# A change to a kernel

A Trainium2 kernel in Tile. Each change is traced through the code before it is run; then its result is given, and at the end why.

## The inputs

From the reference program:

~~~python
D_MODEL = 2048
BATCH = 1
SEQ = 256
DEPTH = 1
CHUNK = 64
Q_BLOCK = 128
D_PLE = 256
EPS = 1e-6
POOL_WIDTH = D_MODEL // 2
POOL_WINDOWS = (2, 4, 8, 16)
POOL_GROUPS = len(POOL_WINDOWS)
POOL_GROUP_WIDTH = POOL_WIDTH // POOL_GROUPS
V_HEAD = 128
MLA_HEADS = (D_MODEL // 2) // V_HEAD
MLA_WIDTH = MLA_HEADS * V_HEAD
QK_NOPE = 128
QK_ROPE = 64
QK_HEAD = QK_NOPE + QK_ROPE
Q_LORA = 512
KV_LORA = 512
ROPE_THETA = 10000.0
MIX_WIDTH = POOL_WIDTH + MLA_WIDTH
IN_COLS = POOL_WIDTH + Q_LORA + KV_LORA + QK_ROPE
PEER_HEADS = 8
PEER_NKEYS = 128
PEER_EXPERTS = PEER_NKEYS * PEER_NKEYS
PEER_DKEY = 256
PEER_HALF = PEER_DKEY // 2
PEER_TOPK = 16
PEER_TOK_BLOCK = 128
N_ATT_HEADS = 8
HEAD_DIM = 128
ATT_WIDTH = N_ATT_HEADS * HEAD_DIM
MOBA_BLOCK = 256
MOBA_TOPK = 3
Q_CHUNK = 128
N_SGU_GROUPS = 8
SGU_GROUP_DIM = 128
SGU_WIDTH = N_SGU_GROUPS * SGU_GROUP_DIM
SGU_CHUNK = 128
IN_WIDTH = 4 * ATT_WIDTH + 3 * SGU_WIDTH + 2 * D_MODEL
NEG_INF = -1e30
def setup_inputs(seed=0):
    out = dict(first_inputs(seed))
    for name, value in second_inputs(seed + 1).items():
        if name != "x":
            out[name + "_2"] = value
    return out
def setup_inputs(seed=0):
    import zlib
    import numpy as np
    out = dict(_drawn_inputs(seed))
    spreads = {}
    factors = {'mix_norm_gain': 3.028,
     'q_lat_gain': 8.0,
     'kv_lat_gain': 6.671,
     'q_norm_gain': 8.0,
     'k_norm_gain': 7.377,
     'ple_norm_gain': 193.078,
     'norm_g_2': 8.0,
     'q_norm_g_2': 34.932,
     'k_norm_g_2': 90.876,
     'sgu_norm_g_2': 24.292,
     'b_spatial_2': 9.861,
     'ffn_norm_gain': 4.114}
    for name, (base, spread) in spreads.items():
        noise = np.random.default_rng([zlib.crc32(name.encode()), seed]).standard_normal(out[name].shape)
        drawn = base * np.exp(spread * noise) if base else spread * noise
        out[name] = __import__('jax').numpy.asarray(drawn.astype(out[name].dtype))
    for name, factor in factors.items():
        out[name] = (out[name] * factor).astype(out[name].dtype)
    return out
~~~

## The kernel

This version passes the check below. Parts that the changes do not touch are left out, as marked.

~~~python
import math
from contextlib import ExitStack
import numpy as np
import concourse.bass as bass
import concourse.tile as tile
from concourse import mybir
from concourse._compat import with_exitstack
from concourse.masks import make_identity
F32 = mybir.dt.float32
F32R = mybir.dt.float32r
BF16 = mybir.dt.bfloat16
I32 = mybir.dt.int32
U32 = mybir.dt.uint32
AF = mybir.ActivationFunctionType
OP = mybir.AluOpType
AX = mybir.AxisListType.X
EPS = 1e-6
GC1 = math.sqrt(2.0 / math.pi)
GC3 = GC1 * 0.044715
NEG = -3.0e38
FH = 64
class Background:
    def __init__(self):
        self.gens, self.credit = [], 0.0
    def add(self, g):
        self.gens.append(g)
    def one(self):
        if not self.gens:
            return 0.0
        try:
            c = next(self.gens[0])
            return 1.0 if c is None else c
        except StopIteration:
            self.gens.pop(0)
            return 0.0
    def run(self, budget):
        self.credit = min(self.credit, 0.0) + budget
        while self.credit > 0 and self.gens:
            self.credit -= self.one()
    def drain(self):
        while self.gens:
            self.one()
        self.credit = 0.0
class Stream:
    def __init__(self):
        self.steps, self.ip, self.im = [], 0, 0
    def prep(self):
        while self.ip < len(self.steps) and self.ip <= self.im + self.steps[self.ip].la:
            self.steps[self.ip].prep()
            self.ip += 1
    def adv(self, n, bg=None, budget=1.0):
        for _ in range(n):
            self.prep()
            self.steps[self.im].mm()
            self.im += 1
            if bg is not None:
                bg.run(budget)
def pipelined(stages, n, cost):
    for i in range(n + len(stages) - 1):
        for s in reversed(range(len(stages))):
            if 0 <= i - s < n:
                stages[s](i - s)
        yield cost
@with_exitstack
def tile_kernel(ctx: ExitStack, tc: tile.TileContext, A, out, dbg=None):
    nc = tc.nc
    V, S, T, G, SP = nc.vector, nc.scalar, nc.tensor, nc.gpsimd, nc.sync
    PS = bass.MemoryType.PSUM
    dbg = dbg or {}
    const = ctx.enter_context(tc.tile_pool(name="const", bufs=1))
    wp = ctx.enter_context(tc.tile_pool(name="wp", bufs=1))
    xp = ctx.enter_context(tc.tile_pool(name="xp", bufs=1))
    psp = ctx.enter_context(tc.tile_pool(name="psp", bufs=4, space=PS))
    ctx.enter_context(tc.manual_schedule())
    def raw_tile():
        return wp.tile([128, 2048], F32, tag="raw", name="raw", bufs=3)
    def wh_tile():
        return wp.tile([128, 512], F32R, tag="wh", name="wh", bufs=8)
    def wl_tile():
        return wp.tile([128, 512], F32R, tag="wl", name="wl", bufs=8)
    def bank(tag):
        return psp.tile([128, 512], F32, tag=tag, name=tag)
    def dump(name, ap):
        if name in dbg:
            SP.dma_start(dbg[name], ap)
    def split(hi, lo, src):
        S.activation(hi, src, AF.Copy)
        V.tensor_tensor(lo, src, hi.bitcast(F32), op=OP.subtract)
    def split_scaled(hi, lo, src, col):
        S.activation(hi, src, AF.Copy, scale=col)
        V.scalar_tensor_tensor(lo, src, col, hi.bitcast(F32), op0=OP.mult, op1=OP.subtract)
    def rsqrt(y, m, n):
        ti = const.tile([128, 16], I32, tag="rs_i", name="rs_i", bufs=2)
        b = const.tile([128, 16], F32, tag="rs_b", name="rs_b", bufs=2)
        ti, b = ti[:, :n], b[:, :n]
        V.tensor_scalar(ti, m.bitcast(I32), 1, None, op0=OP.logical_shift_right)
        V.tensor_scalar(y.bitcast(I32), ti, -1.0, 1597463007.0, op0=OP.mult, op1=OP.add)
        for _ in range(3):
            V.scalar_tensor_tensor(b, y, -0.5, m, op0=OP.mult, op1=OP.mult)
            V.tensor_tensor(b, b, y, op=OP.mult)
            V.scalar_tensor_tensor(y, b, 1.5, y, op0=OP.add, op1=OP.mult)
    def rms_r(y, ssq, n, inv):
        m = const.tile([128, 16], F32, tag="rs_m", name="rs_m", bufs=2)[:, :n]
        V.tensor_scalar(m, ssq, inv, EPS, op0=OP.mult, op1=OP.add)
        rsqrt(y, m, n)
    h = const.tile([128, 2, 2048], F32, name="h")
    ident = const.tile([128, 128], F32, name="ident")
    make_identity(nc, ident)
    gc = const.tile([128, 92], F32, name="gc")
    gst = const.tile([16, 128], F32, name="gst")
# ... lines 111 to 114 left out
    pt = bank("ms")
# ... lines 116 to 118 left out
    def gains_gen():
        g2t = const.tile([76, 128], F32, name="gst2")
# ... lines 121 to 137 left out
        for _ in range(6):
            yield 1.5
        pt = bank("ms")
        T.transpose(pt[:, :76], g2t, ident[:76, :76])
        S.activation(gc[:, 16:92], pt[:, :76], AF.Copy)
        yield 0.3
    def gcol(name, k=0):
        return gc[:, cols[name] + k:cols[name] + k + 1]
    def bcast(ap, n):
        return bass.AP(tensor=ap.tensor, offset=ap.offset, ap=[[0, 128], [1, n]])
    junk = const.tile([128, 512], BF16, name="junk")
    strm = Stream()
    bg = Background()
    class GStep:
        def __init__(self, g, k):
            self.g, self.k = g, k
            self.la = 2 if len(g.chunks) < 3 else 1
        def prep(self):
            g, k = self.g, self.k
            if k % g.kper == 0:
                n = min(g.kper, g.nk - k)
                raw = raw_tile()[:, :n * g.ncols].rearrange("p (k c) -> p k c", k=n)
                src = g.W[(g.k0 + k) * 128:(g.k0 + k + n) * 128, g.col0:g.col0 + g.ncols]
                SP.dma_start(raw, src.rearrange("(k p) c -> p k c", p=128))
                g.raw = raw
            raw = g.raw[:, k % g.kper, :]
            self.w = []
            for c0, sz in g.chunks:
                hi, lo = wh_tile()[:, :sz], wl_tile()[:, :sz]
                split(hi, lo, raw[:, c0:c0 + sz])
                self.w.append((hi, lo))
        def mm(self):
            g, k = self.g, self.k
            if k == 0:
                g.acc = [[bank(g.tags[c]) for c in range(len(g.chunks))] for tb in range(2)]
            first, last = k == 0, k == g.nk - 1
            for tb in range(2):
# ... lines 175 to 189 left out
    C1024 = [(0, 512), (512, 512)]
    def gemm(W, nk, col0, chunks, lhs, evac, k0=0, kper=2, tags=("acc", "acc", "ms"), after=None):
        g = Group()
        g.W, g.nk, g.col0, g.chunks, g.lhs, g.evac, g.k0, g.kper, g.tags, g.after = (
            W, nk, col0, chunks, lhs, evac, k0, kper, tags, after)
        g.ncols = sum(s for _, s in chunks)
        for k in range(nk):
            strm.steps.append(GStep(g, k))
    xt = {}
    def new_xt():
        xt["h"] = xp.tile([128, 16, 256], F32R, tag="xh", name="xh")
        xt["l"] = xp.tile([128, 16, 256], F32R, tag="xl", name="xl")
    def lhs_pair(hi, lo):
        return lambda k, tb: (hi()[:, k, tb * 128:(tb + 1) * 128], lo()[:, k, tb * 128:(tb + 1) * 128])
    lhs_x = lhs_pair(lambda: xt["h"], lambda: xt["l"])
    def transposed(src, col, hi, lo, j, n=2):
        pt = bank("ms")
        for kk in range(n):
            for tb in range(2):
                k = n * j + kk
                T.transpose(pt[:, kk * 256 + tb * 128:kk * 256 + (tb + 1) * 128],
                            src[:, tb, k * 128:(k + 1) * 128], ident)
        for kk in range(n):
            k = n * j + kk
            split_scaled(hi[:, k, :], lo[:, k, :], pt[:, kk * 256:(kk + 1) * 256], col(k))
    def xt_gen(gname, j0, j1):
        for j in range(j0, j1):
            transposed(h, lambda k: gcol(gname, k), xt["h"], xt["l"], j)
            yield
    def flat(t):
        return t.rearrange("p a b -> p (a b)")
    def small(name, n):
        return const.tile([128, n], F32, name=name)
    ssp = {n: const.tile([128, 2, 4], F32, name=f"ss_{n}") for n in ("mix", "ffn", "ple", "n2")}
    rr = {n: small(f"r_{n}", 2) for n in ("mix", "ffn", "ple", "n2")}
    def square_part(name, tb, c0):
        S.activation(junk, h[:, tb, c0:c0 + 512], AF.Square, accum_out=ssp[name][:, tb, c0 // 512:c0 // 512 + 1])
    def finish_r(name):
        ss = const.tile([128, 2], F32, tag="ss2", name="ss2", bufs=2)
        V.tensor_reduce(ss, ssp[name], AX, OP.add)
        rms_r(rr[name], ss, 2, 1.0 / 2048)
    p1 = ExitStack()
    mx = p1.enter_context(tc.tile_pool(name="mx", bufs=1))
    def m8(shape, dt=F32, name="m8"):
        return mx.tile(shape, dt, tag="m8", name=name, bufs=7)
    lat = m8([128, 2, 1024], name="lat")
    krope = mx.tile([128, 2, 64], F32, name="krope")
    xpool = m8([128, 2, 1024], name="xpool")
    band = m8([128, 4, 384], name="band")
    r_lat = mx.tile([128, 4], F32, name="r_lat")
    L = {}
    tabs = {n: mx.tile([128, 2, 64], F32, name=n) for n in ("qc", "qs", "kc", "ks")}
    def ev_lat(tb, c0, sz, ps):
        r = rr["mix"][:, tb:tb + 1]
        n = min(sz, 1024 - c0)
        S.activation(lat[:, tb, c0:c0 + n], ps[:, :n], AF.Copy, scale=r)
        if n < sz:
            S.activation(krope[:, tb], ps[:, n:sz], AF.Copy, scale=r)
    def ev_pool(tb, c0, sz, ps):
        S.activation(xpool[:, tb, c0:c0 + sz], ps, AF.Copy, scale=rr["mix"][:, tb:tb + 1])
    def ev_q(i):
        def f(tb, c0, sz, ps):
            S.activation(L["q"][tb].rearrange("p h d -> p (h d)")[:, 768 * i + c0:768 * i + c0 + sz], ps, AF.Copy,
                         scale=r_lat[:, tb:tb + 1])
        return f
    def ev_kv(base):
        def f(tb, c0, sz, ps):
            S.activation(L["kv"][:, tb].rearrange("p h d -> p (h d)")[:, base + c0:base + c0 + sz], ps, AF.Copy,
                         scale=r_lat[:, 2 + tb:3 + tb])
        return f
    def ev_h(base, ss=None):
        def f(tb, c0, sz, ps):
            d = h[:, tb, base + c0:base + c0 + sz]
            V.tensor_tensor(d, ps, d, op=OP.add)
            if ss:
                square_part(ss, tb, base + c0)
        return f
    gemm(A["w_in"][0], 16, 1024, [(0, 384), (384, 352), (736, 352)], lhs_x, ev_lat, kper=1)
    C512 = [(0, 512)]
    def ev_pool_at(base):
        return lambda tb, c0, sz, ps: ev_pool(tb, base + c0, sz, ps)
    gemm(A["w_in"][0], 16, 0, C512, lhs_x, ev_pool_at(0), kper=4)
# ... lines 272 to 289 left out
    def setup_gen():
        rg = mx.tile([128, 2, 64], F32, name="rg")
        G.dma_start(rg[:, 0], bcast(A["q_norm_gain"][0, 128:192], 64))
        G.dma_start(rg[:, 1], bcast(A["k_norm_gain"][0, 128:192], 64))
        posi = mx.tile([128, 2], I32, name="posi")
        G.dma_start(posi, A["positions"][0].rearrange("(b p) -> p b", p=128))
        inv = mx.tile([128, 32], F32, name="inv")
# ... lines 297 to 310 left out
        V.tensor_scalar(ge, dlt, 0.0, None, op0=OP.is_ge)
        V.tensor_scalar(eq, dlt, 0.0, None, op0=OP.is_equal)
# ... lines 313 to 319 left out
        posf = mx.tile([128, 2], F32, name="posf")
        V.tensor_copy(posf, posi)
        ang = mx.tile([128, 2, 32], F32, name="ang")
        for tb in range(2):
            V.tensor_scalar(ang[:, tb], inv, posf[:, tb:tb + 1], None, op0=OP.mult)
        yield 0.5
        MAGIC = 12582912.0
# ... lines 327 to 329 left out
        trig = mx.tile([128, 2, 2, 32], F32, name="trig")
        kk = mx.tile([128, 2, 32], F32, name="kk")
# ... lines 332 to 353 left out
    def mixstat_gen():
        for c in range(4):
            for tb in range(2):
                square_part("mix", tb, c * 512)
                yield 0.5
        finish_r("mix")
        yield 1.5
# ... lines 361 to 370 left out
    ssl = mx.tile([128, 6], F32, name="ssl")
# ... lines 372 to 381 left out
        for tb in range(2):
# ... lines 383 to 388 left out
    for _ in range(16):
# ... lines 390 to 396 left out
    L["kv"] = mx.tile([128, 2, 8, 256], F32, name="kv")
    def pool_gen():
        dT = xp.tile([128, 8, 256], F32, tag="xh", name="dT")
        wpool = L["wpool"]
        yp = xp.tile([128, 2, 8, 256], F32R, tag="xl", name="yp")
# ... lines 402 to 423 left out
    qkr = {n: mx.tile([128, 4, 256], F32, name=n) for n in ("qTr", "kTr")}
    rqk = {n: mx.tile([128, 2, 8], F32, name=n) for n in ("rq", "rk")}
    ssh = mx.tile([128, 2, 8], F32, name="ssh")
    sqp = mx.tile([128, 8, 64], F32, name="sqp")
    def sumsq(src, n):
        for tb in range(2):
            for hd in range(8):
                S.activation(junk[:, :n], src[tb][:, hd, 0:n], AF.Square, accum_out=ssh[:, tb, hd:hd + 1])
            yield 0.5
    def rotate(dst, x, ct, st, tmp):
        n = x.shape[1]
        cb = ct[:, None, :].to_broadcast([128, n, 64])
        sb = st[:, None, :].to_broadcast([128, n, 64])
        V.tensor_tensor(dst, x, cb, op=OP.mult)
        V.tensor_tensor(tmp, x, sb, op=OP.mult)
        V.tensor_tensor(dst[:, :, 0:32], dst[:, :, 0:32], tmp[:, :, 32:64], op=OP.subtract)
        V.tensor_tensor(dst[:, :, 32:64], dst[:, :, 32:64], tmp[:, :, 0:32], op=OP.add)
    def nope_T(dst, src, colname, hd):
        pt = bank("ms")
        for i in range(2):
            for tb in range(2):
                T.transpose(pt[:, i * 256 + tb * 128:i * 256 + (tb + 1) * 128], src[tb][:, hd + i, 0:128], ident)
        S.activation(dst[:, hd:hd + 2, :].rearrange("p a b -> p (a b)"), pt, AF.Copy, scale=gcol(colname))
    def rope_T(dst, rot, j):
        pt = bank("ms")
        for i in range(2):
            for tb in range(2):
                T.transpose(pt[:, i * 256 + tb * 128:i * 256 + (tb + 1) * 128],
                            rot[:, tb, 4 * j + 2 * i:4 * j + 2 * i + 2, :].rearrange("p a b -> p (a b)"), ident)
        V.tensor_copy(dst[:, 2 * j:2 * j + 2, :].rearrange("p a b -> p (a b)"), pt)
# ... lines 454 to 462 left out
        for tb in range(2):
# ... lines 464 to 472 left out
    krot = mx.tile([128, 2, 64], F32, name="krot")
# ... lines 474 to 482 left out
        for tb in range(2):
# ... lines 484 to 486 left out
        for tb in range(2):
# ... lines 488 to 490 left out
        for tb in range(2):
# ... lines 492 to 500 left out
    mask1 = mx.tile([128, 256], F32, name="mask1")
    G.memset(mask1, 0.0)
    G.memset(mask1[0:64, 192:256], -1e30)
    def softmax(pool, s, ps, rcol, mask, n):
        V.scalar_tensor_tensor(s[:, :n], ps, rcol, mask[:, 256 - n:256], op0=OP.mult, op1=OP.add)
        nm = pool.tile([128, 2], F32, tag="nm", name="nm", bufs=6)
        V.tensor_reduce(nm[:, 0:1], s[:, :n], AX, OP.max, negate=True)
        return nm
    def softmax2(s, nm, n):
        S.activation(s[:, :n], s[:, :n], AF.Exp, bias=nm[:, 0:1], accum_out=nm[:, 1:2])
        V.reciprocal(nm[:, 1:2], nm[:, 1:2])
        S.activation(s[:, :n], s[:, :n], AF.Copy, scale=nm[:, 1:2])
    def probs_T(pool, s0, s1):
        pt = bank("ms")
        T.transpose(pt[:, 0:128], s0[:, 0:128], ident)
        T.transpose(pt[:, 128:256], s1[:, 0:128], ident)
        T.transpose(pt[:, 256:384], s1[:, 128:256], ident)
        pT = pool.tile([128, 384], F32, tag="pT", name="pT", bufs=2)
        S.activation(pT, pt[:, 0:384], AF.Copy)
        return pT
    odone = [0]
    def att_gen():
        rq, kv = rqk["rq"], L["kv"]
        sv, nv, pv = {}, {}, {}
        def scores(hd):
            r, i = 64 * (hd % 2), hd // 2
            ps = bank("ms")
            for tb in range(2):
                n = 128 * (tb + 1)
                o = ps[:, tb * 256:tb * 256 + n]
                T.matmul(o, qkn["qTn"][:, hd, tb * 128:(tb + 1) * 128], qkn["kTn"][:, hd, 0:n], start=True, stop=False)
                T.matmul(o, qkr["qTr"][r:r + 64, i, tb * 128:(tb + 1) * 128], qkr["kTr"][r:r + 64, i, 0:n],
                         start=False, stop=True)
            sv[hd] = [mx.tile([128, 256], F32, tag=f"s{tb}", name=f"s{tb}", bufs=3) for tb in range(2)]
            nv[hd] = [softmax(mx, sv[hd][tb], ps[:, tb * 256:tb * 256 + 128 * (tb + 1)], rq[:, tb, hd:hd + 1], mask1,
                              128 * (tb + 1)) for tb in range(2)]
        def exps(hd):
            for tb in range(2):
                softmax2(sv[hd][tb], nv[hd][tb], 128 * (tb + 1))
        def probs(hd):
            pv[hd] = probs_T(mx, *sv[hd])
        def outs(hd):
            po = bank("ms")
            T.matmul(po[:, 0:256], kv[:, 0, hd, 128:256], pv[hd][:, 0:256], start=True, stop=False)
            T.matmul(po[:, 128:256], kv[:, 1, hd, 128:256], pv[hd][:, 256:384], start=False, stop=True)
            split(ot["h"][:, hd, :], ot["l"][:, hd, :], po[:, 0:256])
            odone[0] = hd + 1
# ... lines 548 to 583 left out
    tk = p2.enter_context(tc.tile_pool(name="tk", bufs=1))
    big = p2.enter_context(tc.tile_pool(name="big", bufs=1))
    PT = big.tile([128, FH, 256], F32, name="PT")
    pq2 = [PT[:, FH - 24 + 8 * i:FH - 16 + 8 * i, :].rearrange("p a b -> p (a b)").rearrange("p (b c) -> p b c", b=2)
           for i in range(2)]
    skT = PT[:, FH - 8:FH, :].rearrange("p a b -> p (a b)").rearrange("p (s n) -> p s n", s=16)
    def t1(dt, name):
        return tk.tile([128, 256], dt, tag="t1", name=name, bufs=5)
    def g2(shape, dt=F32, name="g2"):
        return tk.tile(shape, dt, tag="g2", name=name, bufs=5)
    iota = tk.tile([128, 16], F32, name="iota")
    G.iota(iota, pattern=[[1, 16]], base=0, channel_multiplier=0, allow_small_or_imprecise_dtypes=True)
    r_bc = tk.tile([128, 256], F32, name="r_bc")
    iota8 = tk.tile([128, 128, 8], BF16, name="iota8")
    G.iota(iota8, pattern=[[1, 128], [0, 8]], base=0, channel_multiplier=0, allow_small_or_imprecise_dtypes=True)
    eT = tk.tile([128, 2, 256], BF16, name="eT")
    gT = tk.tile([128, 3, 256], BF16, name="gT")
    vsel2 = [tk.tile([128, 8, 16], F32, name=f"vsel{s}") for s in range(2)]
    i122 = [[tk.tile([128, 8, 16], F32, name=f"i{s}{b}") for s in range(2)] for b in range(2)]
    csel2 = [tk.tile([128, 8, 16], U32, name=f"csel{s}") for s in range(2)]
    esel = [tk.tile([128, 128], F32, name=f"e{s}") for s in range(2)]
    gsel = tk.tile([128, 128], F32, name="gsel")
    PP = {}
    def ev_pq(i):
        def f(tb, c0, sz, ps):
            S.activation(pq2[i][:, tb, c0:c0 + sz], ps, AF.Copy, scale=rr["ffn"][:, tb:tb + 1])
        return f
    for i in range(2):
        gemm(A["w_pq"][0], 16, 1024 * i, C1024, lhs_x, ev_pq(i))
    state = {"fdone": 0, "tdone": 0}
    class UStep:
        def __init__(self, half, f):
            self.half, self.f = half, f
            self.la = 0 if half and not f else 1
        def prep(self):
            e = (self.half * FH + self.f) * 128
            raw = raw_tile()[:, 0:2048]
            SP.dma_start(raw, A["expert_u"][0, e:e + 128, :])
            self.u = []
            for q in range(4):
                pt = bank("ms")
                for i in range(4):
                    k = 4 * q + i
                    T.transpose(pt[:, i * 128:(i + 1) * 128], raw[:, k * 128:(k + 1) * 128], ident)
                hi, lo = wh_tile(), wl_tile()
                split(hi, lo, pt)
                self.u.append((hi, lo))
        def mm(self):
            acc = bank("acc")[:, 0:256]
            for k in range(16):
                hi, lo = self.u[k // 4]
# ... lines 635 to 640 left out
            S.activation(a, acc, AF.Square)
            S.activation(a, a, AF.Copy, scale=GC3, bias=GC1)
            V.tensor_tensor(a, a, acc, op=OP.mult)
            pend.append((self.f, acc, a))
    pend = []
    def u_finish():
        if not pend:
            return
        f, x, a = pend.pop()
        S.activation(a, a, AF.Tanh)
        td = state["tdone"]
        if td:
            V.scalar_tensor_tensor(a[:, :td], a[:, :td], 1.0, x[:, :td], op0=OP.add, op1=OP.mult)
            V.tensor_tensor(PT[:, f, :td], a[:, :td], PT[:, f, :td], op=OP.mult)
        if td < 256:
            V.scalar_tensor_tensor(PT[:, f, td:], a[:, td:], 1.0, x[:, td:], op0=OP.add, op1=OP.mult)
        state["fdone"] = f + 1
    class VStep:
        la = 1
        acc = None
        def __init__(self, half, f):
            self.half, self.f = half, f
        def prep(self):
            e = (self.half * FH + self.f) * 128
            raw = raw_tile()[:, 0:2048]
            SP.dma_start(raw, A["expert_v"][0, e:e + 128, :])
            ph = t1(F32R, "ph")
            pl = t1(F32R, "pl")
            split(ph, pl, PT[:, self.f, :])
            self.p = (ph, pl)
            self.w = []
            for c in range(4):
                hi, lo = wh_tile(), wl_tile()
                split(hi, lo, raw[:, c * 512:(c + 1) * 512])
                self.w.append((hi, lo))
        def mm(self):
            first, last = self.f == 0, self.f == FH - 1
            if first:
                VStep.acc = [[bank("acc" if tb == 0 else "ms") for c in range(4)] for tb in range(2)]
# ... lines 680 to 687 left out
            if last:
                for tb in range(2):
                    for c in range(4):
                        d = h[:, tb, c * 512:(c + 1) * 512]
                        V.tensor_tensor(d, VStep.acc[tb][c], d, op=OP.add)
                        if self.half == 1:
                            square_part("ple", tb, c * 512)
    for half in range(2):
        for f in range(FH):
            strm.steps.append(UStep(half, f))
        for f in range(FH):
            strm.steps.append(VStep(half, f))
    def sk_gen():
        sk = raw_tile().rearrange("p (a b) -> p a b", a=16)
        S.dma_start(sk[:, 0:8], A["sub_k1"][0].rearrange("h n d -> n h d"))
        S.dma_start(sk[:, 8:16], A["sub_k2"][0].rearrange("h n d -> n h d"))
        yield
        yield
        yield
        yield
        for j in range(4):
            pt = bank("ms")
            for i in range(4):
                T.transpose(pt[:, i * 128:(i + 1) * 128], sk[:, 4 * j + i, :], ident)
            V.tensor_copy(skT[:, 4 * j:4 * j + 4, :].rearrange("p a b -> p (a b)"), pt)
            yield
        pt = bank("ms")
        for tb in range(2):
            T.transpose(pt[:, tb * 128:(tb + 1) * 128], rr["ffn"][:, tb:tb + 1].to_broadcast([128, 128]), ident)
        V.tensor_copy(r_bc, pt[:, 0:256])
        yield
    def p_gen():
        pin = g2([128, 2, 256], name="pin")
        S.dma_start(pin, A["p"][0, 0].rearrange("(b p) c -> p b c", p=128))
        PP["h"] = g2([128, 2, 256], F32R, "pph")
        PP["l"] = g2([128, 2, 256], F32R, "ppl")
        yield
        yield
        yield
        pt = bank("ms")
        for kk in range(2):
            for tb in range(2):
                T.transpose(pt[:, kk * 256 + tb * 128:kk * 256 + (tb + 1) * 128],
                            pin[:, tb, kk * 128:(kk + 1) * 128], ident)
        split(flat(PP["h"]), flat(PP["l"]), pt)
        yield
    def scores_gen(grp):
        for h2 in range(2):
            qT = []
            for i in range(2):
                hd = 2 * h2 + i
                pt = bank("ms")
                for side in range(2):
                    for tb in range(2):
                        c0 = hd * 256 + side * 128
                        T.transpose(pt[:, side * 256 + tb * 128:side * 256 + (tb + 1) * 128],
                                    pq2[grp][:, tb, c0:c0 + 128], ident)
                t = g2([128, 2, 256], name="qT")
                S.activation(t.rearrange("p a b -> p (a b)"), pt, AF.Copy)
                qT.append(t)
                yield 0.5
            for tb in range(2):
                ps = bank("ms")
                for i in range(2):
                    for side in range(2):
                        T.matmul(ps[:, (2 * i + side) * 128:(2 * i + side + 1) * 128],
                                 qT[i][:, side, tb * 128:(tb + 1) * 128],
                                 skT[:, side * 8 + 4 * grp + 2 * h2 + i, :], start=True, stop=True)
                s = g2([128, 4, 128], name="sc")
                S.activation(s.rearrange("p a b -> p (a b)"), ps, AF.Copy)
                yield 0.5
                yield from topk_pair(tb, 4 * grp + 2 * h2, s)
    def top16(vals, idx, src, n):
        tmp = g2([128, 256], name="mr")[:, :n]
        V.max(vals[:, 0:8], src)
        V.max_index(idx[:, 0:8], vals[:, 0:8], src)
        V.match_replace(tmp, vals[:, 0:8], src, NEG)
        V.max(vals[:, 8:16], tmp)
        V.max_index(idx[:, 8:16], vals[:, 8:16], tmp)
    def topk_pair(tb, h0, s):
        vsel, i12, csel = vsel2[tb], i122[tb], csel2[tb]
        for i in range(2):
            hd = h0 + i
            v12 = tk.tile([128, 2, 16], F32, tag="v12", name="v12", bufs=2)
            ix = tk.tile([128, 2, 16], U32, tag="ix", name="ix", bufs=2)
# ... lines 773 to 781 left out
    def topk_gen(tb):
        vsel, i12, csel = vsel2[tb], i122[tb], csel2[tb]
        ci = csel.rearrange("p a b -> p (a b)")
        rc = tk.tile([128, 128], U32, tag="rc", name="rc", bufs=2)
        rf = tk.tile([128, 8, 16], F32, tag="rf", name="rf", bufs=2)
        for side in range(2):
            if side == 0:
                V.tensor_scalar(rc, ci, 4, None, op0=OP.logical_shift_right)
            else:
                V.tensor_scalar(rc, ci, 15, None, op0=OP.bitwise_and)
            V.tensor_copy(rf.rearrange("p a b -> p (a b)"), rc)
            for h2 in range(4):
                oh = g2([128, 2, 16, 16], name="oh")
                hs = slice(2 * h2, 2 * h2 + 2)
                V.tensor_tensor(oh, rf[:, hs][:, :, :, None].to_broadcast([128, 2, 16, 16]),
                                iota[:, None, None, :].to_broadcast([128, 2, 16, 16]), op=OP.is_equal)
                V.tensor_tensor(oh, oh, i12[side][:, hs][:, :, None, :].to_broadcast([128, 2, 16, 16]), op=OP.mult)
                V.tensor_reduce(esel[side][:, 32 * h2:32 * h2 + 32].rearrange("p (a b) -> p a b", a=2), oh, AX, OP.add)
                yield 1.9
        g3 = gsel.rearrange("p (a b) -> p a b", a=8)
        V.tensor_tensor(g3, vsel, vsel[:, :, 0:1].to_broadcast([128, 8, 16]), op=OP.subtract)
        S.activation(gsel, gsel, AF.Exp)
        sm = tk.tile([128, 8], F32, tag="sm", name="sm", bufs=2)
        V.tensor_reduce(sm, g3, AX, OP.add)
        V.reciprocal(sm, sm)
        V.scalar_tensor_tensor(g3, g3, 0.5, sm[:, :, None].to_broadcast([128, 8, 16]), op0=OP.mult, op1=OP.mult)
        yield
        pt = bank("ms")
        for i, src in enumerate((esel[0], esel[1], gsel)):
            T.transpose(pt[:, i * 128:(i + 1) * 128], src, ident)
        tt = slice(tb * 128, (tb + 1) * 128)
        S.activation(eT[:, :, tt], pt[:, 0:256].rearrange("p (a b) -> p a b", a=2), AF.Copy)
        S.activation(gT[:, 0, tt], pt[:, 256:384], AF.Copy)
        rest = t1(F32, "rest")
        V.tensor_tensor(rest[:, 0:128], pt[:, 256:384], gT[:, 0, tt], op=OP.subtract)
        V.tensor_copy(gT[:, 1, tt], rest[:, 0:128])
        V.tensor_tensor(gT[:, 2, tt], rest[:, 0:128], gT[:, 1, tt], op=OP.subtract)
        dump(f"e1_{tb}", esel[0])
        dump(f"e2_{tb}", esel[1])
        dump(f"g_{tb}", gsel)
        yield
    def gate_gen(half):
        if half:
            V.tensor_scalar(eT[:, 0, :], eT[:, 0, :], -float(FH), None, op0=OP.add)
        def one_hots(b):
            t = slice(8 * b, 8 * b + 8)
            o2 = g2([128, 128, 8], BF16, "o2")
            o1 = tk.tile([128, FH, 8], BF16, tag="o1", name="o1", bufs=1)
            o3 = tk.tile([128, 3, FH, 8], BF16, tag="o3", name="o3", bufs=2)
            V.tensor_tensor(o2, iota8, eT[:, 1:2, t].to_broadcast([128, 128, 8]), op=OP.is_equal)
            V.tensor_tensor(o1, iota8[:, 0:FH], eT[:, 0:1, t].to_broadcast([128, FH, 8]), op=OP.is_equal)
            V.tensor_tensor(o3, o1[:, None].to_broadcast([128, 3, FH, 8]),
                            gT[:, :, None, t].to_broadcast([128, 3, FH, 8]), op=OP.mult)
            return o2, o3
        def products(oh):
            acc = bank("acc")
            o2, o3 = oh
            for j in range(8):
                for i in range(3):
                    T.matmul(acc[:, j * FH:(j + 1) * FH], o2[:, :, j], o3[:, i, :, j], start=(i == 0), stop=(i == 2))
            return acc
        def place(b, acc):
            fd = state["fdone"]
            av = acc.rearrange("p (t f) -> p f t", f=FH)
            tt = slice(8 * b, 8 * b + 8)
            if fd:
                V.tensor_tensor(PT[:, 0:fd, tt], av[:, 0:fd], PT[:, 0:fd, tt], op=OP.mult)
            if fd < FH:
                S.activation(PT[:, fd:FH, tt], av[:, fd:FH], AF.Copy)
            state["tdone"] = 8 * b + 8
        oh = one_hots(0)
        acc = None
        yield
        for b in range(32):
            if acc is not None:
                place(b - 1, acc)
            acc = products(oh)
            if b < 31:
                oh = one_hots(b + 1)
            yield 3.2
        place(31, acc)
        yield
    def xs_gen():
        for k in range(16):
            x = t1(F32, "xs")
            V.tensor_tensor(x, xt["h"][:, k, :].bitcast(F32), xt["l"][:, k, :].bitcast(F32), op=OP.add)
            V.tensor_tensor(x, x, r_bc, op=OP.mult)
            split(xt["h"][:, k, :], xt["l"][:, k, :], x)
            yield 1.0
    for _ in range(3):
        bg.one()
        strm.adv(1)
    bg.add(sk_gen())
    strm.adv(13, bg, 2)
    bg.drain()
    bg.add(scores_gen(0))
    xs = Background()
    xs.add(xs_gen())
    for k in range(16):
        strm.adv(1, bg, 0.7)
        xs.one()
    bg.add(scores_gen(1))
    bg.add(topk_gen(0))
    bg.add(topk_gen(1))
    bg.add(gate_gen(0))
    strm.adv(FH - 1, bg, 3.3)
    bg.drain()
    strm.adv(1)
    u_finish()
    strm.adv(FH)
    state.update(fdone=0, tdone=0)
    bg.add(gate_gen(1))
    bg.add(p_gen())
    strm.adv(FH - 1, bg, 3.3)
    bg.drain()
    strm.adv(1)
    u_finish()
    pp = None
    def ev_pp(tb, c0, sz, ps):
        S.activation(pp[:, tb, c0:c0 + sz], ps, AF.Copy, scale=0.5)
    def ev_gate(base):
        def f(tb, c0, sz, ps):
            t = g2([128, 512], name="gt")
            S.activation(t, ps, AF.Tanh, scale=rhalf[:, tb:tb + 1])
            V.scalar_tensor_tensor(t, t, 1.0, pp[:, tb, c0:c0 + sz], op0=OP.add, op1=OP.mult)
            d = h[:, tb, base + c0:base + c0 + sz]
            V.tensor_tensor(d, d, t, op=OP.add)
            square_part("n2", tb, base + c0)
        return f
    rhalf = small("rhalf", 2)
    lhs_pp = lhs_pair(lambda: PP["h"], lambda: PP["l"])
    for i in range(2):
        gemm(A["w_ple_proj"][0], 2, 1024 * i, C1024, lhs_pp, ev_pp)
        gemm(A["w_ple_gate"][0], 16, 1024 * i, C1024, lhs_x, ev_gate(1024 * i))
    strm.adv(FH)
    dump("h2", h)
    if "stop2" in dbg:
        return
    pp = PT[:, 0:8, :].rearrange("p a b -> p (a b)").rearrange("p (b c) -> p b c", b=2)
    strm.adv(2)
    finish_r("ple")
    V.tensor_scalar(rhalf, rr["ple"], 0.5, None, op0=OP.mult)
    new_xt()
    bg.add(xt_gen("ple", 0, 8))
    bg.one()
    bg.one()
    strm.adv(16, bg)
    bg.drain()
    strm.adv(2)
    x_old = dict(xt)
    xn2 = {}
    strm.adv(16)
    p2.close()
    dump("h3", h)
    new_xt()
    bg.add(xt_gen("n2", 0, 8))
    bg.one()
    bg.one()
    finish_r("n2")
    p3 = ExitStack()
    b8 = p3.enter_context(tc.tile_pool(name="b8", bufs=1))
    r2 = rr["n2"]
    r2h = small("r2h", 2)
    V.tensor_scalar(r2h, r2, 0.5, None, op0=OP.mult)
    def t8(dt=F32):
        return b8.tile([128, 2048], dt, tag="b8", name="b8", bufs=9)
    B = {}
    def nat(n):
        return B[n].rearrange("p (b c) -> p b c", b=2)
    def get(n, tb):
        return B[n].rearrange("p (b h d) -> p b h d", b=2, d=128)[:, tb]
    def ev_plain(n):
        def f(tb, c0, sz, ps):
            if n not in B:
                B[n] = t8()
            S.activation(nat(n)[:, tb, c0:c0 + sz], ps, AF.Copy, scale=r2[:, tb:tb + 1])
        return f
    def ev_tanh(n):
        def f(tb, c0, sz, ps):
            if n not in B:
                B[n] = t8()
            S.activation(nat(n)[:, tb, c0:c0 + sz], ps, AF.Tanh, scale=r2h[:, tb:tb + 1])
        return f
    def gelu_gen(n):
        for tb in range(2):
            for c in range(2):
                x = nat(n)[:, tb, c * 512:(c + 1) * 512]
                a = b8.tile([128, 512], F32, tag="ga2", name="ga2", bufs=3)
                S.activation(a, x, AF.Square)
                V.tensor_scalar(a, a, GC3, GC1, op0=OP.mult, op1=OP.add)
                V.tensor_tensor(a, a, x, op=OP.mult)
                yield
                S.activation(a, a, AF.Tanh)
                V.scalar_tensor_tensor(x, a, 1.0, x, op0=OP.add, op1=OP.mult)
                yield
    def silu_gen(n):
        for tb in range(2):
            for c in range(2):
                x = nat(n)[:, tb, c * 512:(c + 1) * 512]
                a = b8.tile([128, 512], F32, tag="ga2", name="ga2", bufs=3)
                S.activation(a, x, AF.Tanh, scale=0.5)
                V.scalar_tensor_tensor(x, a, 1.0, x, op0=OP.add, op1=OP.mult)
                yield
    ss8 = b8.tile([128, 2, 8], F32, name="ss8")
    rq2 = b8.tile([128, 2, 8], F32, name="rq2")
    rk2 = b8.tile([128, 2, 8], F32, name="rk2")
    rv2 = b8.tile([128, 2, 8], F32, name="rv2")
    def head_ss(n):
        for tb in range(2):
            for c in range(2):
                a = b8.tile([128, 512], F32, tag="ga2", name="ga2", bufs=3)
                S.activation(a, nat(n)[:, tb, c * 512:(c + 1) * 512], AF.Square)
                V.tensor_reduce(ss8[:, tb, 4 * c:4 * c + 4], a.rearrange("p (h d) -> p h d", d=128), AX, OP.add)
    def qstat_gen():
        head_ss("q")
        yield
        rms_r(flat(rq2), flat(ss8), 16, 1.0 / 128)
        V.tensor_scalar(flat(rq2), flat(rq2), 128 ** -0.5, None, op0=OP.mult)
        yield
    def kstat_gen():
        head_ss("k")
        yield
        rms_r(flat(rk2), flat(ss8), 16, 1.0 / 128)
        yield
        for tb in range(2):
            V.tensor_tensor(get("k", tb), get("k", tb), rk2[:, tb][:, :, None].to_broadcast([128, 8, 128]), op=OP.mult)
            yield
    mask2 = b8.tile([128, 256], F32, name="mask2")
# ... lines 1010 to 1012 left out
    sgain = b8.tile([128, 128], F32, name="sgain")
    wsT = b8.tile([128, 8, 128], F32, name="wsT")
    def ws_gen():
        S.dma_start(sgain, bcast(A["sgu_norm_g_2"][0], 128))
        w = b8.tile([128, 8, 128], F32, name="wsn")
        S.dma_start(w, A["w_spatial_2"][0].rearrange("g t s -> t g s"))
        yield
        yield
        yield
        for j in range(2):
            pt = bank("ms")
            for i in range(4):
                T.transpose(pt[:, i * 128:(i + 1) * 128], w[:, 4 * j + i, :], ident)
            d = wsT[:, 4 * j:4 * j + 4, :]
            V.tensor_copy(flat(d), pt)
            G.affine_select(d, d, pattern=[[0, 4], [1, 128]], compare_op=OP.is_ge, fill=0.0, base=0,
                            channel_multiplier=-1)
            yield
    def att2_gen():
        B["att"] = t8()
        for hd in range(8):
# ... lines 1034 to 1037 left out
            qk = b8.tile([128, 2, 256], F32, tag="qk", name="qk", bufs=2)
# ... lines 1039 to 1046 left out
            s = [b8.tile([128, 256], F32, tag=f"s{tb}", name=f"s{tb}", bufs=2) for tb in range(2)]
# ... lines 1048 to 1062 left out
    TT = {}
    def to_T(n, src, scale):
        TT[n + "h"], TT[n + "l"] = t8(F32R), t8(F32R)
        hi, lo = (TT[n + x].rearrange("p (k t) -> p k t", k=8) for x in "hl")
# ... lines 1067 to 1078 left out
    def ya_gen():
        for tb in range(2):
            V.tensor_tensor(nat("att")[:, tb], nat("att")[:, tb], nat("za")[:, tb], op=OP.mult)
            yield
        dump("att", nat("att"))
        yield from to_T("a", "att", 0.5)
    def vnorm_gen():
        head_ss("vb")
        yield
        rms_r(flat(rv2), flat(ss8), 16, 0.25 / 128)
        V.tensor_scalar(flat(rv2), flat(rv2), 0.5, None, op0=OP.mult)
        yield
        for tb in range(2):
            for g in range(8):
                x = get("vb", tb)[:, g, :]
                V.scalar_tensor_tensor(x, x, rv2[:, tb, g:g + 1], sgain, op0=OP.mult, op1=OP.mult)
            yield
    def sgu_gen():
        for tb in range(2):
# ... lines 1098 to 1112 left out
    def on(*gens):
        def f():
            for g in gens:
                bg.add(g())
        return f
    W2 = A["w_in_2"][0]
    for n, i, ev, after in (
        ("q", 0, ev_plain, on(qstat_gen)),
        ("k", 1, ev_plain, on(kstat_gen)),
        ("v", 2, ev_plain, on(att2_gen)),
        ("za", 3, ev_plain, on(lambda: silu_gen("za"))),
        ("vb", 5, ev_plain, on(lambda: gelu_gen("vb"), vnorm_gen, ya_gen)),
# ... lines 1125 to 1132 left out
    def ev_ya(i):
        def f(tb, c0, sz, ps):
            d = nat(f"ga{i}")[:, tb, c0:c0 + sz]
            V.scalar_tensor_tensor(d, d, 1.0, ps, op0=OP.add, op1=OP.mult)
        return f
    def ev_yb(i):
        def f(tb, c0, sz, ps):
            d = nat(f"gb{i}")[:, tb, c0:c0 + sz]
            a = nat(f"ga{i}")[:, tb, c0:c0 + sz]
            V.scalar_tensor_tensor(d, d, 1.0, ps, op0=OP.add, op1=OP.mult)
            V.tensor_tensor(a, a, d, op=OP.add)
        return f
    def pair_T(n):
        return lhs_pair(lambda: TT[n + "h"].rearrange("p (k t) -> p k t", k=8),
                        lambda: TT[n + "l"].rearrange("p (k t) -> p k t", k=8))
    for i in range(2):
        gemm(A["w_proj_a_2"][0], 8, 1024 * i, C1024, pair_T("a"), ev_ya(i))
        gemm(A["w_proj_b_2"][0], 8, 1024 * i, C1024, pair_T("b"), ev_yb(i))
    def ev_out(base):
        def f(tb, c0, sz, ps):
            d = h[:, tb, base + c0:base + c0 + sz]
            V.scalar_tensor_tensor(d, ps, 0.5, d, op0=OP.mult, op1=OP.add)
            SP.dma_start(out[0, tb * 128:(tb + 1) * 128, base + c0:base + c0 + sz], d)
        return f
    for i in range(2):
        gemm(A["w_out_2"][0], 16, 1024 * i, C1024, lhs_x, ev_out(1024 * i))
    strm.adv(8, bg)
    bg.drain()
    bg.add(ws_gen())
    strm.adv(8, bg)
    strm.adv(16 * 10, bg, 1)
    bg.drain()
    if "att" in dbg:
        dump("q2", nat("ga0"))
    mt = {}
    def merged_gen(i, j0, j1):
        for j in range(j0, j1):
            pt = bank("ms")
            for kk in range(2):
                for tb in range(2):
                    k = 2 * j + kk
                    T.transpose(pt[:, kk * 256 + tb * 128:kk * 256 + (tb + 1) * 128],
                                nat(f"ga{i}")[:, tb, k * 128:(k + 1) * 128], ident)
            k0 = 8 * i + 2 * j
            split(flat(xt["h"][:, k0:k0 + 2, :]), flat(xt["l"][:, k0:k0 + 2, :]), pt)
            yield
    strm.adv(16)
    new_xt()
    bg.add(merged_gen(0, 0, 4))
    strm.adv(8, bg)
    bg.drain()
    strm.adv(8)
    bg.add(merged_gen(1, 0, 4))
    bg.run(1)
    strm.adv(8, bg)
    bg.drain()
    strm.adv(24)
    p3.close()
_INS = ['x', 'p', 'positions', 'mix_norm_gain', 'w_in', 'w_pool', 'pool_scale', 'q_lat_gain', 'kv_lat_gain', 'w_uq',
        'w_ukv', 'q_norm_gain', 'k_norm_gain', 'w_out', 'ffn_norm_gain', 'w_pq', 'sub_k1', 'sub_k2', 'expert_u',
        'expert_v', 'ple_norm_gain', 'w_ple_gate', 'w_ple_proj', 'norm_g_2', 'w_in_2', 'q_norm_g_2', 'k_norm_g_2',
        'sgu_norm_g_2', 'w_spatial_2', 'b_spatial_2', 'w_proj_a_2', 'w_proj_b_2', 'w_out_2']
_OUT = (1, 256, 2048)
def kernel(**inputs):
# ... lines 1197 to 1200 left out
    for name in _INS:
        a = np.ascontiguousarray(inputs[name])
        arrays[f"in_{name}_dram"] = a
        aps[name] = nc.dram_tensor(f"in_{name}_dram", a.shape, mybir.dt.from_np(a.dtype), kind="ExternalInput").ap()
    out = nc.dram_tensor("out_0_dram", _OUT, F32, kind="ExternalOutput").ap()
# ... lines 1206 to 1210 left out
~~~

## The check

Each version is built for the chip and then run in the instruction-level simulator with its race detector on. The run must end, and the outputs must be finite and agree with the reference within bounds. A version can fail by a data race, a semaphore race, a deadlock, NaN or inf, wrong values, a read of memory that it has not written, or a refusal by the build. The simulator fills memory that was never written with NaN and refuses most reads of bytes that still belong to an earlier tile. Tile gives a tile its slot at its first write; tiles of one tag take their slots in the order in which the code first writes them, while other ready work may be reordered; a deadlock over slots is found when the kernel is built.

## Change 1, to the kernel above

~~~diff
--- before.py
+++ after.py
@@ -151,7 +151,7 @@
     class GStep:
         def __init__(self, g, k):
             self.g, self.k = g, k
-            self.la = 2 if len(g.chunks) < 3 else 1
+            self.la = 3 if len(g.chunks) < 3 else 1
         def prep(self):
             g, k = self.g, self.k
             if k % g.kper == 0:
@@ -606,7 +606,10 @@
     PP = {}
     def ev_pq(i):
         def f(tb, c0, sz, ps):
-            S.activation(pq2[i][:, tb, c0:c0 + sz], ps, AF.Copy, scale=rr["ffn"][:, tb:tb + 1])
+            if i:
+                S.activation(pq2[i][:, tb, c0:c0 + sz], ps, AF.Copy)
+            else:
+                S.activation(pq2[i][:, tb, c0:c0 + sz], ps, AF.Copy, scale=rr["ffn"][:, tb:tb + 1])
         return f
     for i in range(2):
         gemm(A["w_pq"][0], 16, 1024 * i, C1024, lhs_x, ev_pq(i))
@@ -701,6 +704,10 @@
         sk = raw_tile().rearrange("p (a b) -> p a b", a=16)
         S.dma_start(sk[:, 0:8], A["sub_k1"][0].rearrange("h n d -> n h d"))
         S.dma_start(sk[:, 8:16], A["sub_k2"][0].rearrange("h n d -> n h d"))
+        pt = bank("ms")
+        for tb in range(2):
+            T.transpose(pt[:, tb * 128:(tb + 1) * 128], rr["ffn"][:, tb:tb + 1].to_broadcast([128, 128]), ident)
+        V.tensor_copy(r_bc, pt[:, 0:256])
         yield
         yield
         yield
@@ -711,11 +718,6 @@
                 T.transpose(pt[:, i * 128:(i + 1) * 128], sk[:, 4 * j + i, :], ident)
             V.tensor_copy(skT[:, 4 * j:4 * j + 4, :].rearrange("p a b -> p (a b)"), pt)
             yield
-        pt = bank("ms")
-        for tb in range(2):
-            T.transpose(pt[:, tb * 128:(tb + 1) * 128], rr["ffn"][:, tb:tb + 1].to_broadcast([128, 128]), ident)
-        V.tensor_copy(r_bc, pt[:, 0:256])
-        yield
     def p_gen():
         pin = g2([128, 2, 256], name="pin")
         S.dma_start(pin, A["p"][0, 0].rearrange("(b p) c -> p b c", p=128))
@@ -736,7 +738,7 @@
             qT = []
             for i in range(2):
                 hd = 2 * h2 + i
-                pt = bank("ms")
+                pt = bank("acc")
                 for side in range(2):
                     for tb in range(2):
                         c0 = hd * 256 + side * 128
@@ -747,7 +749,7 @@
                 qT.append(t)
                 yield 0.5
             for tb in range(2):
-                ps = bank("ms")
+                ps = bank("acc")
                 for i in range(2):
                     for side in range(2):
                         T.matmul(ps[:, (2 * i + side) * 128:(2 * i + side + 1) * 128],
@@ -805,8 +807,8 @@
         V.tensor_reduce(sm, g3, AX, OP.add)
         V.reciprocal(sm, sm)
         V.scalar_tensor_tensor(g3, g3, 0.5, sm[:, :, None].to_broadcast([128, 8, 16]), op0=OP.mult, op1=OP.mult)
-        yield
-        pt = bank("ms")
+        yield 4.0
+        pt = bank("acc")
         for i, src in enumerate((esel[0], esel[1], gsel)):
             T.transpose(pt[:, i * 128:(i + 1) * 128], src, ident)
         tt = slice(tb * 128, (tb + 1) * 128)
@@ -851,14 +853,14 @@
             state["tdone"] = 8 * b + 8
         oh = one_hots(0)
         acc = None
-        yield
+        yield 4.0
         for b in range(32):
             if acc is not None:
                 place(b - 1, acc)
             acc = products(oh)
             if b < 31:
                 oh = one_hots(b + 1)
-            yield 3.2
+            yield 2.6
         place(31, acc)
         yield
     def xs_gen():
@@ -868,18 +870,24 @@
             V.tensor_tensor(x, x, r_bc, op=OP.mult)
             split(xt["h"][:, k, :], xt["l"][:, k, :], x)
             yield 1.0
-    for _ in range(3):
+    strm.adv(2)
+    for _ in range(4):
         bg.one()
         strm.adv(1)
     bg.add(sk_gen())
-    strm.adv(13, bg, 2)
-    bg.drain()
-    bg.add(scores_gen(0))
     xs = Background()
     xs.add(xs_gen())
-    for k in range(16):
-        strm.adv(1, bg, 0.7)
+    for k in range(6, 16):
+        bg.one()
+        if k >= 8:
+            xs.one()
+        strm.adv(1)
+    bg.drain()
+    bg.add(scores_gen(0))
+    for k in range(8):
         xs.one()
+        strm.adv(1, bg, 0.5)
+    strm.adv(8, bg, 1.3)
     bg.add(scores_gen(1))
     bg.add(topk_gen(0))
     bg.add(topk_gen(1))
@@ -892,18 +900,20 @@
     state.update(fdone=0, tdone=0)
     bg.add(gate_gen(1))
     bg.add(p_gen())
-    strm.adv(FH - 1, bg, 3.3)
+    strm.adv(FH - 1, bg, 1.6)
     bg.drain()
     strm.adv(1)
     u_finish()
     pp = None
-    def ev_pp(tb, c0, sz, ps):
-        S.activation(pp[:, tb, c0:c0 + sz], ps, AF.Copy, scale=0.5)
+    def ev_pp(base):
+        def f(tb, c0, sz, ps):
+            S.activation(pp[:, tb, base + c0:base + c0 + sz], ps, AF.Copy, scale=0.5)
+        return f
     def ev_gate(base):
         def f(tb, c0, sz, ps):
             t = g2([128, 512], name="gt")
             S.activation(t, ps, AF.Tanh, scale=rhalf[:, tb:tb + 1])
-            V.scalar_tensor_tensor(t, t, 1.0, pp[:, tb, c0:c0 + sz], op0=OP.add, op1=OP.mult)
+            V.scalar_tensor_tensor(t, t, 1.0, pp[:, tb, base + c0:base + c0 + sz], op0=OP.add, op1=OP.mult)
             d = h[:, tb, base + c0:base + c0 + sz]
             V.tensor_tensor(d, d, t, op=OP.add)
             square_part("n2", tb, base + c0)
@@ -911,32 +921,33 @@
     rhalf = small("rhalf", 2)
     lhs_pp = lhs_pair(lambda: PP["h"], lambda: PP["l"])
     for i in range(2):
-        gemm(A["w_ple_proj"][0], 2, 1024 * i, C1024, lhs_pp, ev_pp)
+        gemm(A["w_ple_proj"][0], 2, 1024 * i, C1024, lhs_pp, ev_pp(1024 * i))
+    for i in range(2):
         gemm(A["w_ple_gate"][0], 16, 1024 * i, C1024, lhs_x, ev_gate(1024 * i))
     strm.adv(FH)
     dump("h2", h)
     if "stop2" in dbg:
         return
-    pp = PT[:, 0:8, :].rearrange("p a b -> p (a b)").rearrange("p (b c) -> p b c", b=2)
+    pp = PT[:, 0:16, :].rearrange("p a b -> p (a b)").rearrange("p (b c) -> p b c", b=2)
     strm.adv(2)
     finish_r("ple")
     V.tensor_scalar(rhalf, rr["ple"], 0.5, None, op0=OP.mult)
     new_xt()
     bg.add(xt_gen("ple", 0, 8))
     bg.one()
+    strm.adv(1)
     bg.one()
+    strm.adv(1)
     strm.adv(16, bg)
     bg.drain()
-    strm.adv(2)
-    x_old = dict(xt)
-    xn2 = {}
-    strm.adv(16)
+    bg.add(xt_gen("n2", 0, 8))
+    strm.adv(1)
+    for j in range(4):
+        strm.adv(2)
+        bg.one()
+    strm.adv(7)
     p2.close()
     dump("h3", h)
-    new_xt()
-    bg.add(xt_gen("n2", 0, 8))
-    bg.one()
-    bg.one()
     finish_r("n2")
     p3 = ExitStack()
     b8 = p3.enter_context(tc.tile_pool(name="b8", bufs=1))
@@ -1156,10 +1167,13 @@
         return f
     for i in range(2):
         gemm(A["w_out_2"][0], 16, 1024 * i, C1024, lhs_x, ev_out(1024 * i))
-    strm.adv(8, bg)
+    strm.adv(2)
+    for j in range(4):
+        bg.one()
+        strm.adv(1)
     bg.drain()
     bg.add(ws_gen())
-    strm.adv(8, bg)
+    strm.adv(10, bg)
     strm.adv(16 * 10, bg, 1)
     bg.drain()
     if "att" in dbg:
@@ -1179,12 +1193,13 @@
     strm.adv(16)
     new_xt()
     bg.add(merged_gen(0, 0, 4))
-    strm.adv(8, bg)
+    strm.adv(2)
+    strm.adv(6, bg)
     bg.drain()
     strm.adv(8)
     bg.add(merged_gen(1, 0, 4))
-    bg.run(1)
-    strm.adv(8, bg)
+    strm.adv(2)
+    strm.adv(6, bg)
     bg.drain()
     strm.adv(24)
     p3.close()
~~~

### Trace

1. The hunks, in order.
 - `GStep.la` goes from 2 to 3 for groups of fewer than three chunks: tags `wh`, `wl`, `raw`.
 - `ev_pq(1)` drops the scale `rr["ffn"]`.
 - `sk_gen` writes `r_bc` in its first segment.
 - `scores_gen` (`pt`, `ps`) and the `pt` of `topk_gen` move from PSUM tag `ms` to `acc`.
 - Some yield costs and one budget change.
 - The driver around the `w_pq` gemms is rewritten, so that `xs_gen` runs earlier.
 - `ev_pp` takes a base, `pp` grows to `PT[:, 0:16, :]`, and the ple gemms are reordered.
 - `xt_gen("n2")` now writes the existing `xt` during the second gate gemm.
 - The driver steps around `ws_gen` and `merged_gen` move.

2. `la = 3`: before `mm(im)`, steps im to im+3 are prepared. With `C1024` that is 4 steps × 2 tiles = 8 `wh`, against `bufs=8`. With `C512` it is 4. Does the seam from VStep to GStep overflow? At im = V62 the prepared set is V62 (4), V63 (4), G0 (2) and G1 (2), which is 12 tiles. The extra splits run on ScalarE and VectorE, and wait for the V62 matmuls on TensorE to release slots. `GStep.prep` puts nothing on TensorE, so V62's matmuls stand behind nothing that waits for G0. V62's own operands were split earlier. The wait crosses engines in one direction and resolves.

3. `raw`: with `kper=2` at most three raw tiles are in view, and each is read by splits issued at prep time. While `sk` holds one slot until its four transposes, the other two recycle through ScalarE and VectorE. No cycle there.

4. Scaling of `pq2[1]`: is x scaled before all of gemm 1? Gemm 0 runs `adv(2)`, then 4 steps, then k = 6..15, which is 16. `xs.one()` at k = 8..15 scales x[0..7], whose gemm 0 steps 0..7 are already issued. In gemm 1, loop trips 0..7 scale x[8..15] and then use x[0..7]; steps 8..15 use x[8..15]. So gemm 0 sees only unscaled x and gemm 1 only scaled x, and dropping the scale in `ev_pq(1)` is consistent.

5. `r_bc` before `xs_gen`: `one()` wastes a call on StopIteration, so the number of `xt_gen("ffn")` segments already taken matters. That lies in the omitted lines 548 to 583. With four taken, the four calls finish it, k=6 pops it, k=7 writes `r_bc`, and k=8 reads it. With two taken, `r_bc` would be read unwritten. The printed lines do not decide this, so no finding rests on it.

6. `scores_gen` in `acc`: who holds that tag? `psp` has `bufs=4`, so 4 `acc` and 4 `ms` banks, all 8 of PSUM. The `w_pq` gemms use the default `tags=("acc", "acc", "ms")` with two chunks. At k == 0, `g.acc = [[bank(g.tags[c]) for c in range(len(g.chunks))] for tb in range(2)]` takes 2 × 2 = 4 `acc` banks. They accumulate through k = 15, and `ev_pq` reads them only after that.

7. The first trip of the new loop for gemm 1: `xs.one()`, then `strm.adv(1, bg, 0.5)`. Inside `adv`, `mm()` of step 0 issues first and takes all four `acc` slots (gemm 0's banks are evacuated by then). Then `bg.run(0.5)` has credit 0.5 > 0 and calls `one()`. `bg.drain()` emptied the list just before, so `gens[0]` is `scores_gen(0)`. Its first segment issues `pt = bank("acc")` and four `T.transpose` into it: a fifth live `acc` tile.

8. Can that slot come free? A release needs `ev_pq(1)` to read one of gemm 1's banks, which needs gemm 1's step 15 on TensorE. Steps 1..15 are issued after these transposes on the same engine. If TensorE keeps code order, the transpose waits for an evacuation, the evacuation waits for the step-15 matmul, and that matmul stands behind the transpose. The cycle is closed.

9. Does TensorE keep code order here? The kernel enters `tc.manual_schedule()` and interleaves its work by hand. If ready matmuls could instead be moved ahead of the blocked transpose, gemm 1 would finish first, since it needs nothing from `scores_gen`. The passing code itself speaks for fixed order: `self.la = 0 if half and not f else 1` holds back the one `UStep.prep` whose `ms` transposes would otherwise be issued before V63's matmuls, while the V accumulators hold all eight banks. That special case serves to keep transposes from waiting ahead of the matmuls that free their bank. On the chip, the Trainium skill's TensorE page lets only weight loads be pulled ahead; matmuls stay in program order, and a transpose is a matmul.

10. Before the change, `scores_gen` drew from `ms`, which a two-chunk gemm does not hold, so no such cycle existed. The move of `xs_gen` and the new budgets do not help: even the smallest budget runs one segment after step 0. The trips at budget 1.3 for steps 8..15 only add more such tiles.

11. `topk_gen` and `scores_gen(1)` run in the UStep phase, where a UStep takes one `acc` bank, with its `pend` partner perhaps a second. Four slots leave room there. `place` follows all score reads in the same generator list, so overwriting `pq2` and `skT` in `PT` is ordered by tracked accesses.

12. `pp`: 16 × 256 = 4096 = 2 × 2048 columns, and bases 0 and 1024 cover it. The steps are proj0 2, proj1 1+1, gate0 16, gate1 1+8+7 = 16, in total 36, matching the queue.

13. `xt_gen("n2")` in place: after gate1 steps 0..2, j=0 overwrites x[0..1]; after 0..4, j=1 overwrites x[2..3]; after 0..8, j=3 overwrites x[6..7]. Every overwritten slice has been read. Its source columns 0..1023 of `h` are final after gate0. Later `adv(2)` uses x[0..1], and four `one()` calls fill x[8..15] before step 5. Consistent.

14. `merged_gen`: two steps move ahead of the background work, and totals stay at 8. `w_out_2` step k reads x[k], and part of its driver's gemm count rests on omitted lines; nothing printed conflicts.

15. Weighing: the fault met first is the fifth `acc` tile in step 7, certain as long as TensorE instructions keep code order, which step 9 supports. The open count in step 5 is only possible, and a slot cycle is found at build before any value is read. The forecast is a deadlock over the PSUM `acc` slots.

Verdict before the run: it deadlocks (chance of passing: 12 in 100).

### Result

The version deadlocked.

~~~text
DeadlockException: Deadlock detected!
Tile acc_3383 (needed by I-3384, InstMatmult from kernel.py::745) is waiting for a slot of tag 'acc' (without tag= or offset=, a tile's tag is its name) of pool 'psp' (bufs=4); all of that tag's slots are held by acc_3367, acc_3368, acc_3369, acc_3370.
Tile raw_3581 (needed by I-3582, InstDMACopy from kernel.py::161) is waiting for a slot of tag 'raw' (without tag= or offset=, a tile's tag is its name) of pool 'wp' (bufs=3); all of that tag's slots are held by raw_3395, raw_3461, raw_3529.
If the tiles on a line above must be live at the same time, raise bufs= for their tag or give some of them another tag.
  line 1221, in kernel: with tile.TileContext(nc) as tc:
~~~

## Trying a fix

Steps 7 and 8 found this: `acc_3383`, needed by the transpose at line 745, is the fifth tile, and `acc_3367` to `acc_3370` are gemm 1's four banks. The `raw_3581` line is likely a consequence. `scores_gen(0)` needs banks outside `acc`; `scores_gen(1)` starts after the gemm.

~~~diff
--- before.py
+++ after.py
@@ -739,5 +739,5 @@
             for i in range(2):
                 hd = 2 * h2 + i
-                pt = bank("acc")
+                pt = bank("acc" if grp else "ms")
                 for side in range(2):
                     for tb in range(2):
@@ -750,5 +750,5 @@
                 yield 0.5
             for tb in range(2):
-                ps = bank("acc")
+                ps = bank("acc" if grp else "ms")
                 for i in range(2):
                     for side in range(2):
~~~

Group 0 now takes `ms`, which a two-chunk gemm never holds, and each bank is evacuated before gemm 1 ends, so the cycle is gone. Group 1, `topk_gen` and the gate products keep `acc` beside at most two UStep banks. Left as risk is step 5's segment count: four taken segments fit the ten calls for k = 6..15 exactly. A hidden second fault is possible but unlikely. Chance of passing: 84 in 100.

The patched version passed the check.

The run confirms that group 0's PSUM banks closed the cycle; the patched version was not run on a chip. The patch cures the fault and gives up `acc` for group 0 alone. "each bank is evacuated before gemm 1 ends" is too strong: group 0's leftover segments may run among the USteps. "at most two UStep banks" guesses at left-out lines 635 to 640. No hunk was tested alone.

## Why change 1 failed

The deciding rule comes from code and message: a tag's slots must not all be held by an accumulation group whose release needs work that stands behind the new request on one engine. Under `manual_schedule()` the hand-written TensorE order fixes which comes first.

On a chip. The build stops while the instructions are being ordered, so no program exists and nothing reaches a chip.

The trace in hindsight. Steps 6 to 9 decided it, and the message confirms the held `acc` slots and the waiting transpose.

Step 3 is false once and leaves out a wait. "until its four transposes": `sk_gen` makes 4 trips of 4, so 16 transposes read `sk`. "the other two recycle through ScalarE and VectorE": this leaves out that the splits also need `wh` and `wl` slots, which matmuls on TensorE release. The three held `raw` tiles of the message do not refute "No cycle there": they are numbered after `acc_3383`, so they belong to gemm 1 and not to `sk`, and the patched version passed with the same `raw` slots.

Step 5 left open a count that rests on left-out lines. The patched version keeps that order of `r_bc` and `xs_gen` and passed, so there is no fault there. It also keeps the seam of 12 tiles from step 2, uncapped, and the run bears out that its wait resolves.

To carry over. When a background generator's PSUM tile moves to another tag, count the slots of that tag held by the accumulation group it is interleaved with. Check whether the matmuls that end that group are issued after the generator's first write on the same engine.
